# Per-half gather semaphores, and a reordered routing tail and first-pass setup before the expert loop

A Trainium2 kernel in raw Bass, reviewed for correctness before it was run.

## The reference

~~~python
import math
import jax, jax.numpy as jnp
from jax import lax
import numpy as np
D_MODEL = 1024
BATCH = 1
SEQ = 1024
DEPTH = 1
CHUNK = 64
D_MIX = D_MODEL
D_CONV = D_MIX // 2
CONV_GROUPS = 8
CONV_WIDTH = 31
HEAD_DIM = 64
N_HEADS = (D_MIX - D_CONV) // HEAD_DIM
N_KV = 2
GROUP = N_HEADS // N_KV
WINDOW = 128
WINDOW_CHUNKS = WINDOW // CHUNK
IN_COLS = 2 * D_CONV + N_HEADS * HEAD_DIM + 2 * N_KV * HEAD_DIM
N_EXPERTS = 32
TOP_K = 4
D_FF = D_MODEL
SWIGLU_LIMIT = 7.0
SWIGLU_ALPHA = 1.702
EXPERT_BLOCK = 128
EPS = 1e-5
kernel_name = "hybrid_conformer_swa_sink_moe_block"
def rms_norm(x, g):
    xf = x.astype(jnp.float32)
    y = xf * lax.rsqrt(jnp.mean(xf * xf, axis=-1, keepdims=True) + EPS)
    return (y * g.astype(jnp.float32)).astype(x.dtype)
def layer_norm(x, g, b):
    xf = x.astype(jnp.float32)
    mu = jnp.mean(xf, axis=-1, keepdims=True)
    var = jnp.mean(jnp.square(xf - mu), axis=-1, keepdims=True)
    y = (xf - mu) * lax.rsqrt(var + EPS)
    return (y * g.astype(jnp.float32) + b.astype(jnp.float32)).astype(x.dtype)
def conformer_conv_group(a, conv_w, conv_b, ln_g, ln_b):
    val, gate = a[..., :D_CONV], a[..., D_CONV:]
    z = val * jax.nn.sigmoid(gate)
    z = lax.conv_general_dilated(
        z, conv_w[:, None, :].astype(z.dtype), window_strides=(1,),
        padding=[(CONV_WIDTH - 1, 0)],
        dimension_numbers=("NWC", "WIO", "NWC"),
        feature_group_count=D_CONV) + conv_b
    z = layer_norm(z, ln_g, ln_b)
    return jax.nn.silu(z)
def swa_sink_attention(q, k, v, q_norm_g, k_norm_g, sinks):
    B, S, _ = q.shape
    NC = S // CHUNK
    q = rms_norm(q.reshape(B, S, N_HEADS, HEAD_DIM), q_norm_g)
    k = rms_norm(k.reshape(B, S, N_KV, HEAD_DIM), k_norm_g)
    q = q.reshape(B, NC, CHUNK, N_KV, GROUP, HEAD_DIM)
    k = k.reshape(B, NC, CHUNK, N_KV, HEAD_DIM)
    v = v.reshape(B, NC, CHUNK, N_KV, HEAD_DIM)
    def band(t):
        parts = []
        for j in range(WINDOW_CHUNKS - 1, -1, -1):
            shifted = jnp.concatenate([jnp.zeros_like(t[:, :j]), t[:, :NC - j]], axis=1) if j > 0 else t
            parts.append(shifted)
        return jnp.concatenate(parts, axis=2)
    kb, vb = band(k), band(v)
    scale = 1.0 / math.sqrt(HEAD_DIM)
    s = jnp.einsum("bnqhgd,bnkhd->bnhgqk", q, kb,
                   preferred_element_type=jnp.float32) * scale
    chunk_id = jnp.arange(NC)[:, None]
    key_chunk_offset = (WINDOW_CHUNKS - 1) - jnp.arange(WINDOW)[None, :] // CHUNK
    valid = chunk_id >= key_chunk_offset
    s = jnp.where(valid[None, :, None, None, None, :], s, jnp.finfo(jnp.float32).min)
    sink = sinks.astype(jnp.float32).reshape(N_KV, GROUP)[None, None, :, :, None, None]
    m = jnp.maximum(jnp.max(s, axis=-1, keepdims=True), sink)
    e = jnp.exp(s - m)
    p = e / (jnp.sum(e, axis=-1, keepdims=True) + jnp.exp(sink - m))
    o = jnp.einsum("bnhgqk,bnkhd->bnqhgd", p.astype(vb.dtype), vb)
    return o.reshape(B, S, N_HEADS * HEAD_DIM)
def clamped_swiglu_expert(xb, w1, b1, w2, b2):
    h = xb @ w1 + b1
    x_glu = jnp.minimum(h[..., :D_FF], SWIGLU_LIMIT)
    x_lin = jnp.clip(h[..., D_FF:], -SWIGLU_LIMIT, SWIGLU_LIMIT)
    act = x_glu * jax.nn.sigmoid(SWIGLU_ALPHA * x_glu) * (x_lin + 1.0)
    return act @ w2 + b2
def moe(xf, router_w, router_b, w1, b1, w2, b2):
    T, D = xf.shape
    logits = (xf @ router_w).astype(jnp.float32) + router_b.astype(jnp.float32)
    top_val, top_idx = lax.top_k(logits, TOP_K)
    gates = jax.nn.softmax(top_val, axis=-1)
    A = T * TOP_K
    e_flat = top_idx.reshape(A)
    order = jnp.argsort(e_flat, stable=True)
    e_sorted = e_flat[order]
    counts = jnp.bincount(e_flat, length=N_EXPERTS)
    start = jnp.cumsum(counts) - counts
    padded = (counts + EXPERT_BLOCK - 1) // EXPERT_BLOCK * EXPERT_BLOCK
    pad_end = jnp.cumsum(padded)
    pad_start = pad_end - padded
    dest_sorted = pad_start[e_sorted] + (jnp.arange(A) - start[e_sorted])
    n_blocks = -(-A // EXPERT_BLOCK) + N_EXPERTS
    P = n_blocks * EXPERT_BLOCK
    slot_token = jnp.zeros((P,), jnp.int32).at[dest_sorted].set((order // TOP_K).astype(jnp.int32))
    block_expert = jnp.minimum(
        jnp.searchsorted(pad_end, jnp.arange(n_blocks) * EXPERT_BLOCK, side="right"),
        N_EXPERTS - 1)
    def run_block(args):
        tok, e = args
        return clamped_swiglu_expert(xf[tok], w1[e], b1[e], w2[e], b2[e])
    ys = lax.map(run_block, (slot_token.reshape(n_blocks, EXPERT_BLOCK), block_expert))
    ys = ys.reshape(P, D)
    dest = jnp.zeros((A,), jnp.int32).at[order].set(dest_sorted.astype(jnp.int32))
    y_assign = ys[dest].reshape(T, TOP_K, D)
    return jnp.einsum("tk,tkd->td", gates.astype(y_assign.dtype), y_assign)
def setup_inputs(seed: int = 0) -> dict:
    key = jax.random.key(seed)
    ks = jax.random.split(key, 20)
    f32 = jnp.float32
    nrm = lambda k, shape, s: jax.random.normal(k, shape, f32) * s
    return {
        "x": nrm(ks[0], (BATCH, SEQ, D_MODEL), 1.0),
        "norm1_g": 1.0 + nrm(ks[1], (D_MODEL,), 0.02),
        "w_in": nrm(ks[2], (D_MODEL, IN_COLS), D_MODEL ** -0.5),
        "conv_w": nrm(ks[3], (CONV_WIDTH, D_CONV), CONV_WIDTH ** -0.5),
        "conv_b": nrm(ks[4], (D_CONV,), 0.02),
        "conv_ln_g": 1.0 + nrm(ks[5], (D_CONV,), 0.02),
        "conv_ln_b": nrm(ks[6], (D_CONV,), 0.02),
        "q_norm_g": 1.0 + nrm(ks[7], (HEAD_DIM,), 0.02),
        "k_norm_g": 1.0 + nrm(ks[8], (HEAD_DIM,), 0.02),
        "sinks": nrm(ks[9], (N_HEADS,), 1.0),
        "w_out": nrm(ks[10], (D_MIX, D_MODEL), D_MIX ** -0.5),
        "norm2_g": 1.0 + nrm(ks[11], (D_MODEL,), 0.02),
        "router_w": nrm(ks[12], (D_MODEL, N_EXPERTS), D_MODEL ** -0.5),
        "router_b": nrm(ks[13], (N_EXPERTS,), 0.01),
        "w1": nrm(ks[14], (N_EXPERTS, D_MODEL, 2 * D_FF), D_MODEL ** -0.5),
        "b1": nrm(ks[15], (N_EXPERTS, 2 * D_FF), 0.02),
        "w2": nrm(ks[16], (N_EXPERTS, D_FF, D_MODEL), D_FF ** -0.5),
        "b2": nrm(ks[17], (N_EXPERTS, D_MODEL), 0.02),
    }
def reference(x, norm1_g, w_in, conv_w, conv_b, conv_ln_g, conv_ln_b, q_norm_g,
              k_norm_g, sinks, w_out, norm2_g, router_w, router_b, w1, b1, w2, b2):
    B, S, D = x.shape
    h = x
    for _ in range(DEPTH):
        u = rms_norm(h, norm1_g)
        proj = u @ w_in
        c0 = 2 * D_CONV
        c1 = c0 + N_HEADS * HEAD_DIM
        c2 = c1 + N_KV * HEAD_DIM
        conv_out = conformer_conv_group(proj[..., :c0], conv_w, conv_b, conv_ln_g, conv_ln_b)
        attn_out = swa_sink_attention(proj[..., c0:c1], proj[..., c1:c2], proj[..., c2:],
                                      q_norm_g, k_norm_g, sinks)
        mixed = jnp.concatenate([conv_out, attn_out], axis=-1)
        h = h + mixed @ w_out
        v = rms_norm(h, norm2_g).reshape(B * S, D)
        h = h + moe(v, router_w, router_b, w1, b1, w2, b2).reshape(B, S, D)
    return h
_drawn_inputs = setup_inputs
def setup_inputs(seed=0):
    import zlib
    import numpy as np
    out = dict(_drawn_inputs(seed))
    spreads = {}
    factors = {'q_norm_g': 6.055, 'k_norm_g': 3.577, 'sinks': 4.121, 'b1': 5.498, 'b2': 6.289}
    for name, (base, spread) in spreads.items():
        noise = np.random.default_rng([zlib.crc32(name.encode()), seed]).standard_normal(out[name].shape)
        drawn = base * np.exp(spread * noise) if base else spread * noise
        out[name] = __import__('jax').numpy.asarray(drawn.astype(out[name].dtype))
    for name, factor in factors.items():
        out[name] = (out[name] * factor).astype(out[name].dtype)
    return out
~~~

## The kernel before

This version passed the check below.

Parts that the change does not touch are left out, as marked.

~~~python
from contextlib import ExitStack
import numpy as np
import concourse.bass as bass
from concourse import mybir
P = 128
SEQ, D = 1024, 1024
NT = SEQ // P
KD = D // P
D_CONV, WIDTH = 512, 31
CT = D_CONV // P
PAD = WIDTH - 1
HD, NH, NKV = 64, 8, 2
GROUP = NH // NKV
QKV = NH * HD + 2 * NKV * HD
CHUNK = 64
WIN = 3 * CHUNK
NE, TOPK, FF = 32, 4, 1024
MT = FF // P
SLOTS = 256
WIDTHS = [128, 136, 144, 152, 160, 176, 192, 256]
TQ = 64
QMAX = NE + SEQ * TOPK // SLOTS
ROW = D + NE
LIMIT, ALPHA, EPS = 7.0, 1.702, 1e-5
NEG = -1.0e30
HALF = 512
def hybrid_block(nc, x, norm1_g, w_in, conv_w, conv_b, conv_ln_g, conv_ln_b, q_norm_g, k_norm_g, sinks,
                 w_out, norm2_g, router_w, router_b, w1, b1, w2, b2, out):
    f32, bf16, i32, u32 = mybir.dt.float32, mybir.dt.bfloat16, mybir.dt.int32, mybir.dt.uint32
    ALU, ACT, AX = mybir.AluOpType, mybir.ActivationFunctionType, mybir.AxisListType
# ... lines 31 to 33 left out
    rows_d = nc.dram_tensor("token_rows", [SEQ, ROW], f32, kind="Internal").ap()
    with ExitStack() as ctx:
        ctx.enter_context(nc.allow_non_contiguous_dma(reason="small constants"))
        def sb(name, shape, dt=f32):
            return ctx.enter_context(nc.sbuf_tensor(name, shape, dt))
        def sem(name):
            return ctx.enter_context(nc.semaphore(name))
        KW = 256
# ... lines 42 to 68 left out
        S = part(9.5, NH, WIN)
# ... lines 70 to 156 left out
        bank = [ctx.enter_context(nc.psum_tensor(f"bank{b}", [P, HALF], f32)) for b in range(8)]
# ... lines 158 to 174 left out
            "conv_done", "mean_mm", "cen_done", "csq_done", "var_mm"))
        lvar, lrs, cn_done, mix_ready = (sem(n) for n in ("lvar", "lrs", "cn_done", "mix_ready"))
        wo_mm, h_ready, h_sq, h_rs, v_ready = (sem(n) for n in ("wo_mm", "h_ready", "h_sq", "h_rs", "v_ready"))
        vt_mm, vt_ev, lg_mm, lg_neg, eg_ready, gate_ready, mask_ready, lt_mm, lt_ev, fold_ready = (
            sem(n) for n in ("vt_mm", "vt_ev", "lg_mm", "lg_neg", "eg_ready", "gate_ready", "mask_ready", "lt_mm", "lt_ev",
                             "fold_ready"))
        y_ready = sem("y_ready")
        row_out = [sem(f"row_out{i}") for i in range(2)]
        h_out = [sem(f"h_out{i}") for i in range(4)]
        rank_mm, diag_ready, tab_mm, tab_ready = (sem(n) for n in ("rank_mm", "diag_ready", "tab_mm", "tab_ready"))
        w1_in = [sem(f"w1_in{c}") for c in range(2)]
        w2_in = [sem(f"w2_in{c}") for c in range(2)]
        oh_ready, idx_mm, idx_ready, gath_in = sem("oh_ready"), sem("idx_mm"), sem("idx_ready"), sem("gath_in")
        xt_mm, xt_ev, cur_ready = sem("xt_mm"), sem("xt_ev"), sem("cur_ready")
        hid_mm, hid_free, g1_ready, sg_ready, sg_free, act_ready = (sem(n) for n in (
            "hid_mm", "hid_free", "g1_ready", "sg_ready", "sg_free", "act_ready"))
        y_mm, yT_ev, yt_mm, yt_ev = sem("y_mm"), sem("yT_ev"), sem("yt_mm"), sem("yt_ev")
        added = [sem(f"added{i}") for i in range(2)]
        pool_past = sem("pool_past")
        dve_own, act_own, pool_own, dve_loop = sem("dve_own"), sem("act_own"), sem("pool_own"), sem("dve_loop")
        N_ROWS, N_SMALL = 10, 4
        ATTN = range(NT)
        EARLY, UNITS = 2, 2 * CT
        def unit_of(s):
            return EARLY + s if EARLY + s < UNITS else None
        block = ctx.enter_context(nc.Block())
        def store_rows(sp, t):
# ... lines 202 to 205 left out
        def expert(w, e):
            return w[e] if isinstance(e, int) else w[ds(e, 1), :, :].rearrange("e a b -> (e a) b")
        def load_w1(sp, c, e):
            src = expert(w1, e)
# ... lines 210 to 217 left out
        def load_b2(sp, e):
            src = b2[e:e + 1, :] if isinstance(e, int) else b2[ds(e, 1), :]
            sp.dma_start(b2_rows, src.to_broadcast([P, D])).then_inc(b2_in, 16)
        @block.sync
        def _(sp):
# ... lines 223 to 250 left out
            for c in range(2):
                load_w1(sp, c, 0)
            sp.wait_ge(var_mm, 2)
            for t in range(NT):
                if t >= 2:
                    sp.wait_ge(h_ready, t - 1)
                sp.dma_start(xh[:, t % 2, :], x2[t * P:(t + 1) * P, :]).then_inc(xh_in[t % 2], 16)
                if t >= 2:
                    store_rows(sp, t - 2)
            for t in range(NT - 2, NT):
                store_rows(sp, t)
            sp.wait_ge(wo_mm, 2 * NT)
            sp.wait_ge(gath_in, 32)
            for c in range(2):
                load_w2(sp, c, 0)
            load_b2(sp, 0)
            sp.wait_ge(tab_ready, 1)
            n_pass = sp.value_load(tabI[0:1, 4 * TQ:4 * TQ + 1], min_val=NE, max_val=QMAX)
            with sp.Fori(1, n_pass) as q:
                e = sp.value_load(tabI[0:1, ds(q, 1)], min_val=0, max_val=NE - 1)
                for c in range(2):
                    sp.wait_ge(hid_mm, q * MT + (4 * c + 4 - MT))
                    load_w1(sp, c, e)
                for c in range(2):
                    sp.wait_ge(y_mm, q * KD + (4 * c + 4 - KD))
                    load_w2(sp, c, e)
                sp.wait_ge(y_ready, q)
                load_b2(sp, e)
        def mixed_bank(t):
            return 4 if t == 0 else 2 * (t % 2)
        def gather(pool, n):
            pool.wait_ge(idx_ready, n)
            pool.sem_inc(pool_past, 1)
            for h in range(2):
                pool.indirect_dma_start(out=gath[:, h, :], out_offset=None, in_=rows_d,
                                        in_offset=bass.IndirectOffsetOnAxis(ap=idx_next[:, h:h + 1], axis=0)
                                        ).then_inc(gath_in, 16)
        def add_rows(pool, h, rows):
            n = rows.shape[0]
            pool.indirect_dma_start(out=out2, out_offset=bass.IndirectOffsetOnAxis(ap=idx_cur[0:n, h:h + 1], axis=0),
                                    in_=rows, in_offset=None, compute_op=ALU.add).then_inc(added[h], 16)
        @block.gpsimd
        def _(pool):
            own = [0]
            def link(ins):
                own[0] += 1
                ins.then_inc(pool_own, 1)
                pool.wait_ge(pool_own, own[0])
            def rsqrt_mean(dst, src, n, done):
                w = src.shape[-1]
                link(pool.tensor_scalar(src, src, 1.0 / n, EPS, ALU.mult, ALU.add))
                pool.tensor_tensor(dst, src, mhalf[:, 0:w], ALU.pow).then_inc(done, 1)
            link(pool.memset(ident[:], 0.0))
            link(pool.affine_select(out=ident[:], in_=ident[:], compare_op=ALU.not_equal, fill=1.0, base=0,
                                    pattern=[[-1, P]], channel_multiplier=1))
            pool.sem_inc(ident_ready, 1)
# ... lines 307 to 312 left out
            link(pool.memset(ones_ln[:], 1.0 / D_CONV))
            link(pool.memset(ones_b[:], 1.0))
            link(pool.affine_select(out=tri_b[:], in_=ones_b[:], compare_op=ALU.is_gt, fill=0.0, base=0,
                                    pattern=[[1, P]], channel_multiplier=-1))
# ... lines 317 to 328 left out
            def glu(i):
                pool.wait_ge(glu_ev, 2 * (i + 1))
                c, h = divmod(i, 2)
                pool.tensor_tensor(zT[:, c, PAD + h * HALF:PAD + (h + 1) * HALF], sigb[:, i % 2, :],
                                   valb[:, i % 2, :], ALU.mult).then_inc(z_ready, 1)
            def qk_rsqrt(s):
                pool.wait_ge(hss, s + 1)
# ... lines 336 to 362 left out
            with pool.Fori(0, n_pass) as q:
                over = pool.value_load(tabI[0:1, ds(q + TQ, 1)])
                pool.wait_ge(cur_ready, q + 1)
                pool.wait_ge(xt_mm, q * 4 + 4)
                gather(pool, q + 2)
                pool.wait_ge(y_ready, q + 1)
# ... lines 369 to 378 left out
        def act_pass(a, q, over):
# ... lines 380 to 385 left out
            def take_yT(d):
                a.wait_ge(y_mm, q8 + d + 1)
                a.activation(yT[:, d, :], bank[2 + d % 2][:, 0:SLOTS], ACT.Copy).then_inc(yT_ev, 1)
            def take_y(b):
                a.wait_ge(yt_mm, q2 + b + 1)
# ... lines 391 to 419 left out
        def _(a):
# ... lines 421 to 457 left out
            def take_val(i, src):
                a.activation(valb[:, i % 2, :], src[:], ACT.Copy).then_inc(glu_ev, 1)
            def tap_zero(i):
                c, h = divmod(i, 2)
# ... lines 462 to 473 left out
            def take_kv(s):
# ... lines 475 to 478 left out
                a.activation(sq[:, HALF:HALF + P], bank[5][:, 0:P], ACT.Square)
                a.activation(vv[:, s, :], bank[5][:, P:2 * P], ACT.Copy).then_inc(kv_ev, 1)
            def take_qT(s):
                a.wait_ge(qt_mm, s + 1)
# ... lines 483 to 513 left out
            def take_PT(s):
                for g in range(NKV):
                    a.wait_ge(pt_mm, 3 * s + g + 1)
                    a.activation(PTc[:, g * GROUP:(g + 1) * GROUP, :],
                                 bank[g][:].rearrange("p (j q) -> p j q", j=GROUP), ACT.Copy).then_inc(pt_ev, 1)
                a.wait_ge(pt_mm, 3 * s + 3)
                a.activation(PTp, bank[2][:].rearrange("p (j q) -> p j q", j=NH), ACT.Copy).then_inc(pt_ev, 1)
            def take_o(s):
                a.wait_ge(o_mm, s + 1)
# ... lines 523 to 576 left out
            def take_vT(t):
                if t >= 1:
                    a.wait_ge(lt_mm, t)
                for b in range(2):
                    a.wait_ge(vt_mm, 2 * t + b + 1)
                    a.activation(vT[:, 4 * b:4 * b + 4, :], bank[4 + b][:].rearrange("p (k q) -> p k q", k=4),
                                 ACT.Copy).then_inc(vt_ev, 1)
            def take_lT(t):
                a.wait_ge(lt_mm, t + 1)
                a.activation(lgT[:], bank[6][:, 0:P], ACT.Copy).then_inc(lt_ev, 1)
            def gate_exp(t):
                a.wait_ge(lg_neg, t + 1)
# ... lines 589 to 591 left out
                    take_vT(t - 1)
                if 1 <= t <= NT:
                    take_lT(t - 1)
                if t < NT:
                    h_square(t)
                if 1 <= t <= NT:
                    gate_exp(t - 1)
            for i in range(2):
                a.wait_ge(h_out[i], 16 * (NT // 4))
            for i in range(4):
                a.wait_ge(xt_mm, i + 1)
                for k in (2 * i, 2 * i + 1):
                    last = a.activation(xT[:, k, :], bank[6][:, (k % 2) * SLOTS:(k % 2 + 1) * SLOTS], ACT.Copy,
                                        scale=col(G2 + k))
                last.then_inc(xt_ev, 1)
            a.sem_inc(yT_ev, 2)
            a.wait_ge(tab_ready, 1)
            n_pass = a.value_load(tabI[0:1, 4 * TQ:4 * TQ + 1], min_val=NE, max_val=QMAX)
            with a.Fori(0, n_pass) as q:
                over = a.value_load(tabI[0:1, ds(q + 64, 1)])
                act_pass(a, q, over)
        OWN = 32
        def dve_pass(v, q, e, e_next, prep, one_hots, take_idx, take_xT):
            q8 = v.snap(q * 8)
            q32 = v.snap(q * OWN)
            own = [0]
            def link(ins):
                own[0] += 1
                ins.then_inc(dve_loop, 1)
                v.wait_ge(dve_loop, q32 + own[0])
            link(v.tensor_copy(b1c[:], b1T[:, ds(e * (2 * MT), 2 * MT)]))
            def hidden_a(m):
# ... lines 624 to 626 left out
                v.wait_ge(hid_mm, q8 + m + 1)
                v.tensor_scalar(g1[:, r, :], bank[r][:, 0:SLOTS], b1c[:, m:m + 1], LIMIT, ALU.add, ALU.min
                                ).then_inc(g1_ready, 1)
                v.tensor_scalar(l1[:, r, :], bank[r][:, SLOTS:], b1c[:, MT + m:MT + m + 1], LIMIT + 1.0,
                                ALU.add, ALU.min).then_inc(hid_free, 1)
            def hidden_b(m):
                r = m % 2
                v.wait_ge(sg_ready, q8 + m + 1)
                own[0] += 1
                v.tensor_tensor(tt[:, r, :], g1[:, r, :], sg[:, r, :], ALU.mult).then_inc(dve_loop, 1)
                v.wait_ge(dve_loop, q32 + own[0])
                v.sem_inc(sg_free, 1)
                v.scalar_tensor_tensor(act[:, m, :], l1[:, r, :], 1.0 - LIMIT, tt[:, r, :], ALU.max, ALU.mult
                                       ).then_inc(act_ready, 1)
            hidden_a(0)
            for m in range(1, MT):
                hidden_a(m)
                hidden_b(m - 1)
                if m == 1:
                    link(prep(rank[:, :, ds(e_next, 1)].rearrange("p t o -> p (t o)"), baseB[:, ds(q + 1, 1)]))
                    one_hots()
                if m == 3:
                    for i in range(2):
                        v.wait_ge(added[i], q * 16 + 16)
                    v.wait_ge(gath_in, q * 32 + 32)
                    v.tensor_copy(idx_cur[:], idx_next[:])
                    link(v.tensor_copy(gate_cur[:], gath[:, :, ds(e + D, 1)].rearrange("p h o -> p (h o)")))
                    v.sem_inc(cur_ready, 1)
                if m == 4:
                    v.wait_ge(idx_mm, q + 2)
                    first, second = take_idx()
                    link(first)
                    second().then_inc(idx_ready, 1)
            hidden_b(MT - 1)
            q4 = v.snap(q * 4 + 4)
            for i in range(4):
                take_xT(q4, i)
            v.sem_inc(dve_loop, OWN - own[0])
            v.wait_ge(b2_in, q * 16 + 16)
            for b in range(2):
                v.wait_ge(yt_ev, q * 2 + b + 1)
                for h in range(2):
                    y = ytok[:, h, b * HALF:(b + 1) * HALF]
                    last = v.scalar_tensor_tensor(y, b2_rows[:, b * HALF:(b + 1) * HALF], gate_cur[:, h:h + 1], y,
                                                  ALU.mult, ALU.add)
            last.then_inc(y_ready, 1)
        @block.vector
        def _(v):
# ... lines 675 to 682 left out
            def norm_x(t):
                v.wait_ge(xrs, t + 1)
                v.tensor_scalar(xin[:, t, :], xin[:, t, :], rs[:, 0, t:t + 1], None, ALU.mult).then_inc(u_ready, 1)
            def take_uT(g):
                h, k = divmod(g, KD)
# ... lines 688 to 698 left out
            v.wait_ge(ident_ready, 1)
            v.tensor_reduce(fold[:], ident[:].rearrange("p (g e) -> p e g", g=4), AX.X, ALU.add).then_inc(fold_ready, 1)
            v.wait_ge(small_in, 16 * N_SMALL)
            for k in range(KD):
# ... lines 703 to 707 left out
            SPLIT = 16
# ... lines 709 to 725 left out
            def norm_qk(s, blocks):
# ... lines 727 to 737 left out
                v.tensor_tensor(qn[:, GROUP], qs[:, HALF:HALF + P].rearrange("p (g d) -> p g d", g=NKV),
                                r[:, NH:10].unsqueeze(2).to_broadcast([P, NKV, HD]), ALU.mult).then_inc(qn_ready, 1)
            def softmax_a(s):
                v.wait_ge(s_ev, 4 * s + 4)
                link(v.tensor_reduce(mx[:], S, AX.X, ALU.max))
                link(v.tensor_tensor(mx[:], mx[:], sink[:], ALU.max))
                v.tensor_scalar_mul(nmx[:], mx[:], -1.0)
                v.tensor_tensor(sd[:], sink[:], mx[:], ALU.subtract).then_inc(m_ready, 1)
            def softmax_b(s):
                v.wait_ge(e_ready, s + 1)
# ... lines 748 to 767 left out
            for i in range(2 * CT):
                h, c = divmod(i, CT)
                v.wait_ge(mean_mm, h + 1)
                t_ = cT[:, c, h * HALF:(h + 1) * HALF]
                v.tensor_tensor(t_, t_, bank[6 + h][:], ALU.subtract).then_inc(cen_done, 1)
            for h in range(2):
                v.wait_ge(var_mm, h + 1)
                v.tensor_scalar_add(rln[:, h, :], bank[6 + h][:], EPS).then_inc(lvar, 1)
            for i in range(2 * CT):
# ... lines 777 to 780 left out
                t_ = cT[:, c, h * HALF:(h + 1) * HALF]
                v.tensor_tensor(t_, t_, rln[:, h, :], ALU.mult).then_inc(cn_done, 1)
            v.wait_ge(cn_done, 2 * CT)
            def residual(t):
# ... lines 785 to 798 left out
            def route(t):
# ... lines 800 to 806 left out
                for k in range(1, TOPK):
                    dst = Mf[:, t, :] if k == TOPK - 1 else mk[:, k % 2, :]
                    link(v.scalar_tensor_tensor(dst, iota_e[:], ixf[:, k:k + 1], mk[:, (k - 1) % 2, :],
                                                ALU.is_equal, ALU.add))
                v.tensor_copy(Mb[:, t, :], Mf[:, t, :]).then_inc(mask_ready, 1)
                v.wait_ge(eg_ready, t + 1)
                link(v.tensor_tensor(gg[:], eg[:], Mf[:, t, :], ALU.mult))
                link(v.tensor_reduce(gs[:, 1:2], gg[:], AX.X, ALU.add))
                link(v.reciprocal(gs[:, 2:3], gs[:, 1:2]))
                v.tensor_scalar(vrow[:, t % 2, D:ROW], gg[:], gs[:, 2:3], None, ALU.mult).then_inc(gate_ready, 1)
            for t in range(NT + 1):
                if t < NT:
                    residual(t)
                    norm_v(t)
                if 1 <= t <= NT:
                    route(t - 1)
            v.wait_ge(rank_mm, 1)
            v.tensor_copy(pos[:].rearrange("p t e -> p (t e)"), bank[0][:, 0:NT * NE])
            link(v.tensor_copy(nE[:], bank[0][:, NT * NE:NT * NE + NE]))
            link(v.tensor_tensor(rka[:], tokid[:].unsqueeze(2).to_broadcast([P, NT, NE]), pos[:], ALU.subtract))
            link(v.tensor_tensor(rka[:], rka[:], nE[:].unsqueeze(1).to_broadcast([P, NT, NE]), ALU.add))
            link(v.tensor_tensor(rkd[:], pos[:], rka[:], ALU.subtract))
            link(v.tensor_tensor(rkd[:], rkd[:], Mf[:], ALU.mult))
            link(v.tensor_tensor(rank[:], rka[:], rkd[:], ALU.add))
            def prep(ranks, base):
                return v.tensor_scalar(r8[:], ranks, base, None, ALU.subtract)
            def one_hots():
                for t in range(NT):
                    last = v.tensor_scalar(onehot[:, t, :], iota_s[:], r8[:, t:t + 1], None, ALU.is_equal)
                last.then_inc(oh_ready, 1)
            link(prep(rank[:, :, 0], 0.0))
            one_hots()
            def take_idx():
                halves = idf[:].rearrange("p (h c) -> p c h", c=2)
                return v.tensor_copy(idf[:], bank[6][:, 0:4]), lambda: v.scalar_tensor_tensor(
                    idx_next[:], halves[:, 0], float(P), halves[:, 1], ALU.mult, ALU.add)
            v.wait_ge(idx_mm, 1)
            first, second = take_idx()
            link(first)
            second().then_inc(idx_ready, 1)
            link(v.memset(cum[:], 0.0))
            link(v.tensor_scalar(tb[:, 0, :], nE[:], float(SLOTS), 1.0, ALU.is_gt, ALU.add))
            link(v.scalar_tensor_tensor(tb[:, 1, :], nE[:], 2.0 * SLOTS, tb[:, 0, :], ALU.is_gt, ALU.add))
            link(v.scalar_tensor_tensor(cum[:, 0, 16:], nE[:], 3.0 * SLOTS, tb[:, 1, :], ALU.is_gt, ALU.add))
            for i in range(5):
                k = 1 << i
# ... lines 853 to 855 left out
            link(v.tensor_scalar(tb[:, 0, :], last_pass, qcol[:], None, ALU.is_le))
            link(v.tensor_tensor(tb[:, 1, :], tb[:, 0, :], last_pass, ALU.mult))
            v.tensor_reduce(tc[:, 0:1], tb[:, 0, :], AX.X, ALU.add)
            link(v.tensor_reduce(tc[:, 1:2], tb[:, 1, :], AX.X, ALU.max))
            link(v.tensor_scalar(tb[:, 0, :], iota_e[:], tc[:, 0:1], None, ALU.is_equal))
            link(v.tensor_tensor(tb[:, 1, :], tb[:, 0, :], nE[:], ALU.mult))
            v.tensor_reduce(tc[:, 2:3], tb[:, 1, :], AX.X, ALU.add)
            link(v.tensor_tensor(tc[:, 3:4], qcol[:], tc[:, 1:2], ALU.subtract))
            link(v.tensor_scalar_mul(tc[:, 3:4], tc[:, 3:4], float(SLOTS)))
            link(v.tensor_tensor(tc[:, 4:5], tc[:, 2:3], tc[:, 3:4], ALU.subtract))
            link(v.tensor_scalar(tb[:, 0, 0:len(WIDTHS) - 1], limits[:], tc[:, 4:5], None, ALU.is_lt))
            link(v.tensor_reduce(tc[:, 5:6], tb[:, 0, 0:len(WIDTHS) - 1], AX.X, ALU.add))
# ... lines 868 to 870 left out
            EXPERT, BASE, TIER, VALID, OWN_KEY, AT, RUN, PAST, WRAP = 0, 3, 5, 6, 7, 8, 9, 10, 11
# ... lines 872 to 875 left out
            link(v.tensor_tensor(t1(TIER), t1(TIER), t1(AT), ALU.add))
            v.tensor_scalar(diag[:, 0:TQ], of_pass, t1(TIER), None, ALU.mult).then_inc(diag_ready, 1)
            v.wait_ge(tab_mm, 1)
            link(v.tensor_copy(hits, bank[1][:, 0:TQ]))
# ... lines 880 to 890 left out
            link(v.tensor_scalar(diag[:, 5 * TQ:5 * TQ + 1], t1(TIER), hits[:, 0:1], None, ALU.is_lt))
            link(v.scalar_tensor_tensor(t1(WRAP), diag[:, 5 * TQ:5 * TQ + 1], float(len(WIDTHS)), t1(TIER), ALU.mult,
                                        ALU.add))
            link(v.tensor_scalar(t1(PAST), qcol[:], float(TQ), 1000.0, ALU.is_ge, ALU.mult))
            link(v.tensor_tensor(t1(AT), t1(AT), t1(PAST), ALU.add))
            link(v.tensor_scalar(circ, iota_q[:], t1(AT), None, ALU.is_equal))
            for i, c in enumerate((EXPERT, TIER, RUN, WRAP, BASE)):
                last = v.tensor_scalar(diag[:, i * TQ:(i + 1) * TQ], circ, t1(c), None, ALU.mult)
            last.then_inc(diag_ready, 1)
            v.wait_ge(tab_mm, 2)
            v.tensor_copy(tabI[:, 0:4 * TQ], bank[1][:, 0:4 * TQ])
            v.tensor_copy(baseB[:], bank[1][:, 4 * TQ:5 * TQ])
            v.tensor_scalar(tabI[:, 4 * TQ + 1:4 * TQ + 2], bank[1][:, 5 * TQ:5 * TQ + 1], 0.0, 1.0, ALU.is_gt, ALU.add)
            v.tensor_copy(tabI[:, 4 * TQ:4 * TQ + 1], last_pass[:, NE - 1:NE]).then_inc(tab_ready, 1)
            def take_xT(before, i):
                v.wait_ge(xt_mm, before + i + 1)
                for k in (2 * i, 2 * i + 1):
                    last = v.tensor_scalar(xT[:, k, :], bank[6][:, (k % 2) * SLOTS:(k % 2 + 1) * SLOTS],
                                           col(G2 + k), None, ALU.mult)
                last.then_inc(xt_ev, 1)
            v.sem_inc(hid_free, 2)
            v.sem_inc(sg_free, 2)
            for i in range(4):
                v.wait_ge(h_out[i], 16 * (NT // 4))
            v.wait_ge(tab_ready, 1)
            n_pass = v.value_load(tabI[0:1, 4 * TQ:4 * TQ + 1], min_val=NE, max_val=QMAX)
            with v.Fori(0, n_pass) as q:
                e = v.value_load(tabI[0:1, ds(q, 1)])
                e_next = v.value_load(tabI[0:1, ds(q + 1, 1)])
                dve_pass(v, q, e, e_next, prep, one_hots, take_idx, take_xT)
        def pe_pass(pe, q, n, halves, slots_to_tokens, trans_x):
            mm = pe.matmul
            q2, q4, q8 = pe.snap(q * 2), pe.snap(q * 4 + 4), pe.snap(q * 8)
            q16, q32 = pe.snap(q * 16 + 16), pe.snap(q * 32 + 32)
            pe.wait_ge(xt_ev, q4)
            for m in range(MT):
                if m % 4 == 0:
                    pe.wait_ge(w1_in[m // 4], q32)
                pe.wait_ge(hid_free, q8 + m + 1)
                for side in range(2):
                    lo = side * FF + m * P
                    for k in range(KD):
                        last = mm(bank[m % 2][:, side * SLOTS:side * SLOTS + n],
                                  w1_sb[:, k, lo:lo + P], xT[:, k, 0:n],
                                  start=k == 0, stop=k == KD - 1)
                last.then_inc(hid_mm, 1)
                if m == 3:
                    slots_to_tokens(q + 2)
            def down(d, ms):
                if 0 in ms:
                    if d % 4 == 0:
                        pe.wait_ge(w2_in[d // 4], q16)
                    pe.wait_ge(yT_ev, q8 + d + 1)
                for m in ms:
# ... lines 945 to 951 left out
            def trans_y(d):
# ... lines 953 to 957 left out
                c = (d % 4) * P
                pe.transpose(bank[4 + d // 4][:, c:c + P], yT[:, d, 0:P], ident[:])
                last = pe.transpose(bank[7][:, c:c + P], yT[:, d, P:], ident[:])
                if d % 4 == 3:
                    last.then_inc(yt_mm, 1)
            def down_rows(b, ms):
                if 0 in ms:
                    pe.wait_ge(w2_in[b], q16)
                    pe.wait_ge(yt_ev, q2)
                for m in ms:
                    if b == 0:
                        pe.wait_ge(act_ready, q8 + m + 1)
                    last = mm(bank[4 + b][:], act[:, m, 0:P], w2_sb[:, m, b * HALF:(b + 1) * HALF],
                              start=m == 0, stop=m == MT - 1)
                if MT - 1 in ms:
                    last.then_inc(yt_mm, 1)
            if n == P:
                down_rows(0, range(4))
                pe.wait_ge(gath_in, q32 + 32)
                pe.wait_ge(idx_ready, q + 2)
                trans_x(q4, 0, halves)
                down_rows(0, range(4, 7))
                trans_x(q4, 1, halves)
                down_rows(0, [7])
                down_rows(1, range(2))
                trans_x(q4, 2, halves)
                down_rows(1, range(2, 4))
                trans_x(q4, 3, halves)
                down_rows(1, range(4, MT))
                return
            down(0, range(MT - 1))
            down(1, range(MT - 1))
            down(0, [MT - 1])
            pe.wait_ge(gath_in, q32 + 32)
            pe.wait_ge(idx_ready, q + 2)
            trans_x(q4, 0)
            down(1, [MT - 1])
            down(2, range(MT))
            trans_y(0)
            down(3, range(MT))
            trans_y(1)
            trans_x(q4, 1)
            down(4, range(MT))
            trans_y(2)
            down(5, range(MT))
            trans_y(3)
            trans_x(q4, 2)
            down(6, range(MT))
            trans_y(4)
            trans_x(q4, 3)
            down(7, range(MT))
            trans_y(5)
# ... lines 1010 to 1012 left out
        def _(pe):
            mm = pe.matmul
            pe.wait_ge(ident_ready, 1)
            pe.wait_ge(rows_in, 16 * N_ROWS)
            pe.transpose(bank[4][:, 0:30], rows30[0:30, :], ident[0:30, 0:30])
            for c in range(CT):
                last = pe.transpose(bank[4][:, CW + c * WIDTH:CW + (c + 1) * WIDTH], rows_cw[0:WIDTH, c * P:(c + 1) * P],
                                    ident[0:WIDTH, 0:WIDTH])
            last.then_inc(cols_mm, 1)
            def trans_u(h):
                pe.wait_ge(u_ready, 4 * (h + 1))
                for g in range(h * KD, (h + 1) * KD):
                    if g >= 2:
                        pe.wait_ge(ut_act if g % 2 == 0 else ut_dve, g // 2)
                    for t in range(4):
                        last = pe.transpose(bank[6 + g % 2][:, t * P:(t + 1) * P],
# ... lines 1029 to 1079 left out
            def trans_q(s):
# ... lines 1081 to 1086 left out
                if s >= 1 and unit_of(s - 1) is not None:
                    pe.wait_ge(glu_ev, 2 * unit_of(s - 1) + 2)
                pe.transpose(bank[7][:, 0:P], flat[:, GROUP, :], ident[:]).then_inc(qt_mm, 1)
            def scores(s):
                pe.wait_ge(qt_ev, s + 1)
# ... lines 1092 to 1167 left out
            def channel_sum(src, ready, done):
                for h in range(2):
                    ready(h)
                    for c in range(CT):
                        last = mm(bank[6 + h][:], ones_ln[:], src[:, c, h * HALF:(h + 1) * HALF], start=c == 0,
                                  stop=c == CT - 1)
                    last.then_inc(done, 1)
# ... lines 1175 to 1178 left out
            trans_p(NT - 1)
            weigh_v(NT - 1)
            channel_sum(sqT, lambda h: pe.wait_ge(csq_done, CT * (h + 1)), var_mm)
            out_half(1, 0)
            out_half(2, 0)
            def fold_logits(u):
                pe.wait_ge(lt_ev, u + 1)
                mm(bank[6][:, P:P + NE], lgT[:], fold[:], start=True, stop=True).then_inc(lg_mm, 1)
            for t in range(NT + 1):
                if t < NT:
                    if t >= 3:
                        out_half(t, 0)
                if 1 <= t <= NT:
                    u = t - 1
                    pe.wait_ge(v_ready, u + 1)
                    if u == 0:
                        pe.wait_ge(q_ev, NT)
                    for b in range(2):
                        if u >= 1:
                            pe.wait_ge(vt_ev, 2 * u)
                        for k in range(4):
                            c = 4 * b + k
                            last = pe.transpose(bank[4 + b][:, k * P:(k + 1) * P],
                                                vrow[:, u % 2, c * P:(c + 1) * P], ident[:])
                        last.then_inc(vt_mm, 1)
                if t >= 2:
                    fold_logits(t - 2)
                if t < NT:
                    if t == 0:
                        pe.wait_ge(mix_ready, CT)
                    if t == NT // 2:
                        pe.wait_ge(mix_ready, 2 * CT)
                    out_half(t, 1)
                if 1 <= t <= NT:
                    u = t - 1
                    pe.wait_ge(vt_ev, 2 * u + 2)
                    if u == 0:
                        pe.wait_ge(lvar, 2)
                    else:
                        pe.wait_ge(lg_neg, u)
                    for j in range(2):
                        for g in range(4):
                            last = mm(bank[6][g * NE:(g + 1) * NE, 0:P], rw[:, 4 * j + g, :], vT[:, 4 * j + g, :],
                                      start=j == 0, stop=j == 1)
                    last.then_inc(lt_mm, 1)
            fold_logits(NT - 1)
            pe.wait_ge(mask_ready, NT)
            pe.wait_ge(h_ready, NT)
            for t in range(NT + 1):
                for u in range(min(t, NT - 1) + 1):
                    own_tile = u == t
                    last = mm(bank[0][:, t * NE:(t + 1) * NE], tri_b[:] if own_tile else ones_b[:], Mb[:, u, :],
                              start=u == 0, stop=u == min(t, NT - 1))
            last.then_inc(rank_mm, 1)
            def slots_to_tokens(n):
                pe.wait_ge(oh_ready, n)
                for h in range(2):
                    for t in range(NT):
                        last = mm(bank[6][:, 2 * h:2 * h + 2], onehot[:, t, h * P:(h + 1) * P], tokcode[:, t, :],
                                  start=t == 0, stop=t == NT - 1)
                last.then_inc(idx_mm, 1)
            def trans_x(before, i, halves=2):
                if i >= 1:
                    pe.wait_ge(xt_ev, before + i)
                for k in (2 * i, 2 * i + 1):
                    for h in range(halves):
                        last = pe.transpose(bank[6][:, (k % 2) * SLOTS + h * P:(k % 2) * SLOTS + (h + 1) * P],
                                            gath[:, h, k * P:(k + 1) * P], ident[:])
                last.then_inc(xt_mm, 1)
            slots_to_tokens(1)
            pe.wait_ge(diag_ready, 1)
            mm(bank[1][:, 0:TQ], ones_f[:], diag[:, 0:TQ], start=True, stop=True).then_inc(tab_mm, 1)
            pe.wait_ge(gath_in, 32)
            for i in range(4):
                trans_x(0, i)
            pe.wait_ge(diag_ready, 2)
            mm(bank[1][:, 0:5 * TQ + 4], ones_f[:], diag[:], start=True, stop=True).then_inc(tab_mm, 1)
            pe.wait_ge(tab_ready, 1)
            n_laps = pe.value_load(tabI[0:1, 4 * TQ + 1:4 * TQ + 2], min_val=1, max_val=2)
            done = pe.alloc_register("passes_done")
            pe.reg_mov(done, 0)
            with pe.Fori(0, n_laps) as lap:
                lap8 = pe.snap(lap * len(WIDTHS))
                def passes(begin, end, n, halves):
                    with pe.Fori(begin, end):
                        q = pe.snap(done, min_val=0, max_val=QMAX - 1)
                        pe_pass(pe, q, n, halves, slots_to_tokens, trans_x)
                        pe.reg_add(done, done, 1)
                for i, n in enumerate(WIDTHS):
                    first = pe.snap(done, min_val=0, max_val=QMAX)
                    tier = pe.value_load(tabI[0:1, ds(first + 3 * TQ, 1)])
                    tier = pe.snap(tier - lap8)
                    with pe.If(tier < i + 1):
                        length = pe.value_load(tabI[0:1, ds(first + 2 * TQ, 1)], min_val=1, max_val=QMAX)
                        if i > 0:
                            passes(0, length, n, 2)
                        else:
                            with pe.If(length > 1):
                                passes(1, length, n, 1)
                            passes(0, 1, n, 2)
_INS = ["x", "norm1_g", "w_in", "conv_w", "conv_b", "conv_ln_g", "conv_ln_b", "q_norm_g", "k_norm_g", "sinks",
        "w_out", "norm2_g", "router_w", "router_b", "w1", "b1", "w2", "b2"]
def kernel(**inputs):
# ... lines 1282 to 1285 left out
    for name in _INS:
        a = np.ascontiguousarray(inputs[name])
        arrays[f"in_{name}"] = a
        args.append(nc.dram_tensor(f"in_{name}", a.shape, mybir.dt.from_np(a.dtype), kind="ExternalInput").ap())
    out = nc.dram_tensor("out", (1, SEQ, D), mybir.dt.float32, kind="ExternalOutput").ap()
# ... lines 1291 to 1294 left out
~~~

## The change

The change shortens the serial stretch between routing and the first expert pass. The token gather gets one completion semaphore per half, so the first transposes can start when half 0 lands, and they alternate between banks 6 and 7. Only expert 0's ranks are computed before the first one-hots; the full rank table moves behind the pass tables. The rank matmuls start as masks arrive, and the next-to-last logit fold moves earlier.

~~~diff
--- before.py
+++ after.py
@@ -183,9 +183,10 @@
         h_out = [sem(f"h_out{i}") for i in range(4)]
         rank_mm, diag_ready, tab_mm, tab_ready = (sem(n) for n in ("rank_mm", "diag_ready", "tab_mm", "tab_ready"))
         w1_in = [sem(f"w1_in{c}") for c in range(2)]
         w2_in = [sem(f"w2_in{c}") for c in range(2)]
-        oh_ready, idx_mm, idx_ready, gath_in = sem("oh_ready"), sem("idx_mm"), sem("idx_ready"), sem("gath_in")
+        oh_ready, idx_mm, idx_ready = sem("oh_ready"), sem("idx_mm"), sem("idx_ready")
+        gath_in = [sem(f"gath_in{h}") for h in range(2)]
         xt_mm, xt_ev, cur_ready = sem("xt_mm"), sem("xt_ev"), sem("cur_ready")
         hid_mm, hid_free, g1_ready, sg_ready, sg_free, act_ready = (sem(n) for n in (
             "hid_mm", "hid_free", "g1_ready", "sg_ready", "sg_free", "act_ready"))
         y_mm, yT_ev, yt_mm, yt_ev = sem("y_mm"), sem("yT_ev"), sem("yt_mm"), sem("yt_ev")
@@ -259,9 +260,10 @@
                     store_rows(sp, t - 2)
             for t in range(NT - 2, NT):
                 store_rows(sp, t)
             sp.wait_ge(wo_mm, 2 * NT)
-            sp.wait_ge(gath_in, 32)
+            for h in range(2):
+                sp.wait_ge(gath_in[h], 16)
             for c in range(2):
                 load_w2(sp, c, 0)
             load_b2(sp, 0)
             sp.wait_ge(tab_ready, 1)
@@ -283,9 +285,9 @@
             pool.sem_inc(pool_past, 1)
             for h in range(2):
                 pool.indirect_dma_start(out=gath[:, h, :], out_offset=None, in_=rows_d,
                                         in_offset=bass.IndirectOffsetOnAxis(ap=idx_next[:, h:h + 1], axis=0)
-                                        ).then_inc(gath_in, 16)
+                                        ).then_inc(gath_in[h], 16)
         def add_rows(pool, h, rows):
             n = rows.shape[0]
             pool.indirect_dma_start(out=out2, out_offset=bass.IndirectOffsetOnAxis(ap=idx_cur[0:n, h:h + 1], axis=0),
                                     in_=rows, in_offset=None, compute_op=ALU.add).then_inc(added[h], 16)
@@ -600,9 +602,9 @@
                 a.wait_ge(h_out[i], 16 * (NT // 4))
             for i in range(4):
                 a.wait_ge(xt_mm, i + 1)
                 for k in (2 * i, 2 * i + 1):
-                    last = a.activation(xT[:, k, :], bank[6][:, (k % 2) * SLOTS:(k % 2 + 1) * SLOTS], ACT.Copy,
+                    last = a.activation(xT[:, k, :], bank[6 + i % 2][:, (k % 2) * SLOTS:(k % 2 + 1) * SLOTS], ACT.Copy,
                                         scale=col(G2 + k))
                 last.then_inc(xt_ev, 1)
             a.sem_inc(yT_ev, 2)
             a.wait_ge(tab_ready, 1)
@@ -647,9 +649,10 @@
                     one_hots()
                 if m == 3:
                     for i in range(2):
                         v.wait_ge(added[i], q * 16 + 16)
-                    v.wait_ge(gath_in, q * 32 + 32)
+                    for h in range(2):
+                        v.wait_ge(gath_in[h], q * 16 + 16)
                     v.tensor_copy(idx_cur[:], idx_next[:])
                     link(v.tensor_copy(gate_cur[:], gath[:, :, ds(e + D, 1)].rearrange("p h o -> p (h o)")))
                     v.sem_inc(cur_ready, 1)
                 if m == 4:
@@ -820,23 +823,22 @@
                     norm_v(t)
                 if 1 <= t <= NT:
                     route(t - 1)
             v.wait_ge(rank_mm, 1)
-            v.tensor_copy(pos[:].rearrange("p t e -> p (t e)"), bank[0][:, 0:NT * NE])
+            pos_mm = bank[0][:, 0:NT * NE].rearrange("p (t e) -> p t e", e=NE)
             link(v.tensor_copy(nE[:], bank[0][:, NT * NE:NT * NE + NE]))
-            link(v.tensor_tensor(rka[:], tokid[:].unsqueeze(2).to_broadcast([P, NT, NE]), pos[:], ALU.subtract))
-            link(v.tensor_tensor(rka[:], rka[:], nE[:].unsqueeze(1).to_broadcast([P, NT, NE]), ALU.add))
-            link(v.tensor_tensor(rkd[:], pos[:], rka[:], ALU.subtract))
-            link(v.tensor_tensor(rkd[:], rkd[:], Mf[:], ALU.mult))
-            link(v.tensor_tensor(rank[:], rka[:], rkd[:], ALU.add))
+            link(v.scalar_tensor_tensor(rka[:, :, 0], tokid[:], nE[:, 0:1], pos_mm[:, :, 0], ALU.add, ALU.subtract))
+            link(v.tensor_tensor(rkd[:, :, 0], pos_mm[:, :, 0], rka[:, :, 0], ALU.subtract))
+            link(v.tensor_tensor(rkd[:, :, 0], rkd[:, :, 0], Mf[:, :, 0], ALU.mult))
+            link(v.tensor_tensor(r8[:], rka[:, :, 0], rkd[:, :, 0], ALU.add))
             def prep(ranks, base):
                 return v.tensor_scalar(r8[:], ranks, base, None, ALU.subtract)
             def one_hots():
                 for t in range(NT):
                     last = v.tensor_scalar(onehot[:, t, :], iota_s[:], r8[:, t:t + 1], None, ALU.is_equal)
                 last.then_inc(oh_ready, 1)
-            link(prep(rank[:, :, 0], 0.0))
             one_hots()
+            v.tensor_copy(pos[:], pos_mm)
             def take_idx():
                 halves = idf[:].rearrange("p (h c) -> p c h", c=2)
                 return v.tensor_copy(idf[:], bank[6][:, 0:4]), lambda: v.scalar_tensor_tensor(
                     idx_next[:], halves[:, 0], float(P), halves[:, 1], ALU.mult, ALU.add)
@@ -909,8 +911,13 @@
                                            col(G2 + k), None, ALU.mult)
                 last.then_inc(xt_ev, 1)
             v.sem_inc(hid_free, 2)
             v.sem_inc(sg_free, 2)
+            link(v.tensor_tensor(rka[:], tokid[:].unsqueeze(2).to_broadcast([P, NT, NE]), pos[:], ALU.subtract))
+            link(v.tensor_tensor(rka[:], rka[:], nE[:].unsqueeze(1).to_broadcast([P, NT, NE]), ALU.add))
+            link(v.tensor_tensor(rkd[:], pos[:], rka[:], ALU.subtract))
+            link(v.tensor_tensor(rkd[:], rkd[:], Mf[:], ALU.mult))
+            link(v.tensor_tensor(rank[:], rka[:], rkd[:], ALU.add))
             for i in range(4):
                 v.wait_ge(h_out[i], 16 * (NT // 4))
             v.wait_ge(tab_ready, 1)
             n_pass = v.value_load(tabI[0:1, 4 * TQ:4 * TQ + 1], min_val=NE, max_val=QMAX)
@@ -972,9 +979,10 @@
                 if MT - 1 in ms:
                     last.then_inc(yt_mm, 1)
             if n == P:
                 down_rows(0, range(4))
-                pe.wait_ge(gath_in, q32 + 32)
+                for h in range(2):
+                    pe.wait_ge(gath_in[h], q16)
                 pe.wait_ge(idx_ready, q + 2)
                 trans_x(q4, 0, halves)
                 down_rows(0, range(4, 7))
                 trans_x(q4, 1, halves)
@@ -987,9 +995,10 @@
                 return
             down(0, range(MT - 1))
             down(1, range(MT - 1))
             down(0, [MT - 1])
-            pe.wait_ge(gath_in, q32 + 32)
+            for h in range(2):
+                pe.wait_ge(gath_in[h], q16)
             pe.wait_ge(idx_ready, q + 2)
             trans_x(q4, 0)
             down(1, [MT - 1])
             down(2, range(MT))
@@ -1187,8 +1196,10 @@
             for t in range(NT + 1):
                 if t < NT:
                     if t >= 3:
                         out_half(t, 0)
+                if t == NT:
+                    fold_logits(NT - 2)
                 if 1 <= t <= NT:
                     u = t - 1
                     pe.wait_ge(v_ready, u + 1)
                     if u == 0:
@@ -1200,9 +1211,9 @@
                             c = 4 * b + k
                             last = pe.transpose(bank[4 + b][:, k * P:(k + 1) * P],
                                                 vrow[:, u % 2, c * P:(c + 1) * P], ident[:])
                         last.then_inc(vt_mm, 1)
-                if t >= 2:
+                if 2 <= t < NT:
                     fold_logits(t - 2)
                 if t < NT:
                     if t == 0:
                         pe.wait_ge(mix_ready, CT)
@@ -1221,16 +1232,19 @@
                             last = mm(bank[6][g * NE:(g + 1) * NE, 0:P], rw[:, 4 * j + g, :], vT[:, 4 * j + g, :],
                                       start=j == 0, stop=j == 1)
                     last.then_inc(lt_mm, 1)
             fold_logits(NT - 1)
-            pe.wait_ge(mask_ready, NT)
+            def rank_terms(t, us):
+                for u in us:
+                    pe.wait_ge(mask_ready, u + 1)
+                    last = mm(bank[0][:, t * NE:(t + 1) * NE], tri_b[:] if u == t else ones_b[:], Mb[:, u, :],
+                              start=u == 0, stop=u == min(t, NT - 1))
+                return last
             pe.wait_ge(h_ready, NT)
-            for t in range(NT + 1):
-                for u in range(min(t, NT - 1) + 1):
-                    own_tile = u == t
-                    last = mm(bank[0][:, t * NE:(t + 1) * NE], tri_b[:] if own_tile else ones_b[:], Mb[:, u, :],
-                              start=u == 0, stop=u == min(t, NT - 1))
-            last.then_inc(rank_mm, 1)
+            for t in range(NT - 1):
+                rank_terms(t, range(t + 1))
+            rank_terms(NT, range(NT))
+            rank_terms(NT - 1, range(NT)).then_inc(rank_mm, 1)
             def slots_to_tokens(n):
                 pe.wait_ge(oh_ready, n)
                 for h in range(2):
                     for t in range(NT):
@@ -1247,15 +1261,28 @@
                 last.then_inc(xt_mm, 1)
             slots_to_tokens(1)
             pe.wait_ge(diag_ready, 1)
             mm(bank[1][:, 0:TQ], ones_f[:], diag[:, 0:TQ], start=True, stop=True).then_inc(tab_mm, 1)
-            pe.wait_ge(gath_in, 32)
-            for i in range(4):
-                trans_x(0, i)
+            def first_x(i, h):
+                if i >= 2 and h == 0:
+                    pe.wait_ge(xt_ev, i - 1)
+                for k in (2 * i, 2 * i + 1):
+                    last = pe.transpose(bank[6 + i % 2][:, (k % 2) * SLOTS + h * P:(k % 2) * SLOTS + (h + 1) * P],
+                                        gath[:, h, k * P:(k + 1) * P], ident[:])
+                if h == 1:
+                    last.then_inc(xt_mm, 1)
+            for h in range(2):
+                pe.wait_ge(gath_in[h], 16)
+                for i in range(2):
+                    first_x(i, h)
             pe.wait_ge(diag_ready, 2)
             mm(bank[1][:, 0:5 * TQ + 4], ones_f[:], diag[:], start=True, stop=True).then_inc(tab_mm, 1)
+            for h in range(2):
+                first_x(2, h)
             pe.wait_ge(tab_ready, 1)
             n_laps = pe.value_load(tabI[0:1, 4 * TQ + 1:4 * TQ + 2], min_val=1, max_val=2)
+            for h in range(2):
+                first_x(3, h)
             done = pe.alloc_register("passes_done")
             pe.reg_mov(done, 0)
             with pe.Fori(0, n_laps) as lap:
                 lap8 = pe.snap(lap * len(WIDTHS))
~~~

## The check

The check is the build for the chip, then a run in the instruction-level simulator with its race detector on. The run must end, and the outputs must be finite and agree with the reference within bounds. The ways it can end:

A. it passes
B. a data race: two accesses to the same memory (SBUF, PSUM or DRAM) that nothing orders, a PSUM bank conflict among them
C. a semaphore race: a wait that different increments can meet, or an increment or clear that is not ordered with a wait and can change what the wait sees
D. deadlock or hang: instructions wait on each other for ever, whether the build finds the cycle, the simulator stops, or the run times out
E. NaN or inf turns up in an output or on the way
F. wrong values: finite, but they differ from the reference by more than the check allows
G. a read of memory that was never written or still holds another tile's data, or an access out of bounds
H. the build refuses the kernel: no space, an operand or instruction that the hardware rules do not allow, or a check of the builder such as low-precision accumulation
I. the chip stops the program with an error

## The review, before the run

**Gather semaphores, in order of risk.** `gather(pool, n)` now adds 16 to each of `gath_in[0]` and `gath_in[1]`. Gather 1 runs before the loop, and pass q issues `gather(pool, q + 2)`. So gather n has landed when both semaphores hold 16n.

- SP waits for 16 on each half, where it waited for 32 in total. This is gather 1, and it is right.
- DVE at `m == 3` waits `gath_in[h]` for `q * 16 + 16`, where it waited for `q * 32 + 32`. This is gather q+1, the current rows, and it is right.
- PE in `pe_pass` used to wait `gath_in` for `q32 + 32`. With `q32 = q * 32 + 32` that is `q*32 + 64`, which is gather q+2.
- PE now waits `gath_in[h]` for `q16`. With `q16 = pe.snap(q * 16 + 16)` that is gather q+1 only. The matching value would be `q16 + 16`.

In pass 0 PE waits for 16, which it already saw before `first_x`. It then waits `idx_ready` for 2 and runs `trans_x(q4, 0, halves)`, which reads `gath`. Pool starts gather 2 into the same `gath` after the same `idx_ready` count of 2. Nothing else on PE's path waits for that DMA: `act_ready`, `w2_in`, `yt_ev` and `xt_ev` do not depend on its completion. The next consumer of the count is DVE at `m == 3` of pass 1, which is too late.

The Trainium skill's DMA page says that only the full completion count shows the data has landed. So PE's reads and the DMA's writes of `gath` are unordered in every pass, in both the `n == P` branch and the wider branch. An early read would give pass q+1 the rows of pass q, with the new indices and gates. A late read would give right values, but the pair is still a race. Stale rows are finite, so NaN is not the likely symptom.

**Reverse direction on `gath`.** Pool waits `xt_mm` for `q*4 + 4` before each new gather. `first_x` increments once per i, at `h == 1`, giving four. Safe.

**Banks 6 and 7 in the first transposes.** `slots_to_tokens(1)` writes bank 6 and DVE reads it. `idx_ready`, the gather and `gath_in[0]` then order `first_x(0, 0)` after that read. `first_x(2, 0)` waits `xt_ev` for 1 and `first_x(3, 0)` for 2, so each bank is drained before reuse. ACT reads `bank[6 + i % 2]`, which matches. Bank 7's earlier variance read is covered by `lvar` at 2. Pass 0 starts after `xt_ev` reaches 4. Safe.

**Bank 0 and `pos`.** The copy to `pos` now follows `one_hots()`. The next PE write to bank 0 waits for `hid_free`, raised after many linked DVE waits. Safe.

**Rank matmuls.** Each `rank_terms` call finishes its group before the next starts, so start flags do not cut an open sum. `mask_ready` at u+1 covers `Mb[:, u, :]`, and `h_ready` at NT covers bank 0's earlier readers. The group at NT−1 is issued last and carries `rank_mm`. Safe.

**Logit folds.** Folds 0 to 5 run at t = 2 to 7, fold 6 at t = NT before the transposes, and fold 7 after. `lt_ev` at NT−1 comes from ACT's previous step, so there is no cycle.

**Numerics and operands.** Expert 0's rank is (tokid + nE) − pos, then the masked select; these are the same integers as before. Each DVE instruction has at most one PSUM tensor input. The full `rank` is linked before the pass loop reads it.

**Residual doubt.** The late `rka`, `rkd` and `rank` writes could overlap aliased storage whose layout is not shown.

The place deserving least trust is `pe.wait_ge(gath_in[h], q16)`, in both branches of `pe_pass`.

Chances: A 3%, B 85%, C 3%, D 1%, E 1%, F 5%, G 1%, H 1%, I 0%.

Forecast: B.

## The result

The version failed with a data race.

~~~text
RaceCondition: Single-core race (core 0)
READ(arena) without proper synchronization with prior op WRITE(arena) that updates gath_in0 to 32, but this READ only waited on gath_in0 >= 16. The prior op is SDMA packets on SWDGE queue 0 (qPoolDynamic) engines 0,1,2,3,4,5,6,7,8,9,10,11,12,13,14,15 (#4 on engine 0).
Prior Instruction I-442 :  PL DMACopy out=[dt.float32@arena_set+32768:[[47296, 128], [1, 1056]]] in=[dt.float32@token_rows_set:[[1056, 1024], [1, 1056]], dt.int32@idx_next_set:[[2, 128], [1, 1]], R[Pool_last_index_440]] queue=qPoolDynamic mode=Copy oob_is_err=True cce_op=AluOpType.bypass single_packet=False ant_dge_precooked=False  update:S[gath_in0]+=16
Current Instruction I-4307 :  PE Matmult wait:S[idx_ready]>=R[PE_tmp_4192] out=[dt.float32@bank6_set:[[512, 128], [1, 128]]] in=[dt.float32@ident_set:[[128, 128], [1, 128]], dt.float32@arena_set+32768:[[47296, 128], [1, 128]]] start_tensor_calc=True stop_tensor_calc=True is_transpose=True tile_size=(128, 128) tile_position=(0, 0) 
~~~

## The repair

A later version passed the same check. Against the failing version:

~~~diff
--- before.py
+++ after.py
@@ -975,35 +975,35 @@
                     if b == 0:
                         pe.wait_ge(act_ready, q8 + m + 1)
                     last = mm(bank[4 + b][:], act[:, m, 0:P], w2_sb[:, m, b * HALF:(b + 1) * HALF],
                               start=m == 0, stop=m == MT - 1)
                 if MT - 1 in ms:
                     last.then_inc(yt_mm, 1)
             if n == P:
                 down_rows(0, range(4))
                 for h in range(2):
-                    pe.wait_ge(gath_in[h], q16)
+                    pe.wait_ge(gath_in[h], q16 + 16)
                 pe.wait_ge(idx_ready, q + 2)
                 trans_x(q4, 0, halves)
                 down_rows(0, range(4, 7))
                 trans_x(q4, 1, halves)
                 down_rows(0, [7])
                 down_rows(1, range(2))
                 trans_x(q4, 2, halves)
                 down_rows(1, range(2, 4))
                 trans_x(q4, 3, halves)
                 down_rows(1, range(4, MT))
                 return
             down(0, range(MT - 1))
             down(1, range(MT - 1))
             down(0, [MT - 1])
             for h in range(2):
-                pe.wait_ge(gath_in[h], q16)
+                pe.wait_ge(gath_in[h], q16 + 16)
             pe.wait_ge(idx_ready, q + 2)
             trans_x(q4, 0)
             down(1, [MT - 1])
             down(2, range(MT))
             trans_y(0)
             down(3, range(MT))
             trans_y(1)
             trans_x(q4, 1)
             down(4, range(MT))
~~~

## Which parts matter

Each of these was run through the same check:

- only the part of the repair at lines 984 to 984 (from `pe.wait_ge(gath_in[h], q16)`) of the failing version: failed with a data race, as before
- only the part of the repair at lines 1000 to 1000 (from `pe.wait_ge(gath_in[h], q16)`) of the failing version: failed with a data race, as before

## Why

**The fault.** Two waits in `pe_pass` name the wrong gather. `pe.wait_ge(gath_in[h], q16)` stands once under `if n == P:` and once in the wider branch, before `trans_x` reads `gath`.

Gather n is issued by `gather(pool, n)` and now adds 16 to each half's semaphore, so it has landed when both hold 16n. In pass q, PE transposes the rows of the next pass, which Pool fetches with `gather(pool, q + 2)`. The wait must therefore reach 16(q+2) = `q * 16 + 32`.

The old wait did the same job on the shared semaphore. With `q32` equal to `q * 32 + 32`, `q32 + 32` is `q * 32 + 64`, which is 32 for each of q+2 gathers. The new wait uses `q16`, which `pe_pass` defines as `q * 16 + 16`. That is the right count for `w2_in`, which adds 16 once per pass, but for the gathers it names number q+1. The extra step of one gather, the `+ 32` of the old line, was lost in the halving.

**How the message comes about.** "only waited on gath_in0 >= 16" is `q16` at q = 0. The prior write "updates gath_in0 to 32": gather 1 raised half 0 to 16, so the write is the half-0 DMA of gather 2, issued by Pool in its pass 0. PE had already waited for 16 in the first-pass setup before `first_x(0, 0)`, so in pass 0 the new wait adds nothing.

The remaining wait on the reading instruction, `idx_ready` at `q + 2`, is also what Pool waits for before it issues the gather. It shows that the indices exist, not that the rows have landed. The transpose and the DMA name the same place, `arena_set+32768`. The read begins where the DMA's rows begin, its result goes to the start of `bank6` and it carries the `idx_ready` wait, so it is the half-0, k = 0 transpose of `trans_x(q4, 0)`.

**The repair.** Both waits become `q16 + 16`, that is `q * 16 + 32`. In pass 0 this is 32, the value the message names as missing. It orders every read in the four `trans_x` calls after the full completion of gather q+2, on both halves. This cures the fault, because it restores the order the old wait gave and does not hide the access from the checker.

Both sites are needed. With only the line at 984 repaired the check still reported a data race, and with only the line at 1000 repaired it did too. So each branch left unrepaired races by itself in these runs.

**What has nothing to do with it.** The repair leaves the rest of the change alone: SP's waits for 16, the DVE wait `v.wait_ge(gath_in[h], q * 16 + 16)`, `first_x` over banks 6 and 7, the rank matmuls, the folds and the delayed rank table. The repaired version passed with all of them in place.

**What is not settled.** The message does not say which branch its instruction came from. No printed message shows the same race in a later pass or on half 1. The arithmetic gives it for both, and since pass 0 takes one branch only, one of the two part runs must have raced in a later pass. No run shows what values an early read would have produced.

## On a chip

It could do harm: the Trainium skill's page "DMA: Bandwidth & Descriptors" says only the full completion count shows that a transfer's data has landed, so PE could transpose old or half-replaced rows into the next pass and give wrong outputs with no error. Whether the read would actually come early on a chip depends on timing, and no run shows it.

## The review in hindsight

The review named the cause and chose the right letter. The deciding step was to turn each wait back into a gather number: "With `q32 = q * 32 + 32` that is `q*32 + 64`, which is gather q+2", against `q16`, "that is gather q+1 only". It also gave the matching value, `q16 + 16`, which is the repair.

It then closed the obvious way out by noting that Pool starts gather 2 "after the same `idx_ready` count of 2" and that nothing else on PE's path depends on the DMA's completion. It named both branches, which the part runs confirm. Its prediction for pass 0, a wait for 16 that PE had already seen, agrees with the message's "only waited on gath_in0 >= 16". The places it called safe stayed unchanged in the version that passed.

## What to carry to other kernels

When one shared semaphore is split into several, translate each old wait into the event it names (here, which gather) and compute the new target from that event. A register snapped for another semaphore, such as `q16` for `w2_in`, may be one step behind for a producer that runs a pass ahead. A wait for a DMA's inputs, such as its indices, does not order a reader after the DMA's writes. Check every branch that holds the same wait, since here repairing either one alone still failed.
